# Mixer block with attention, convolution, spatial gating and a gated FFN

A Trainium2 kernel in Tile, and a series of changes to it. Each change is traced through the code, then its result is given.

The kernel splits the fp32 operands of its projections into an F32R high part and a remainder, and forms each of their products from three matmuls that accumulate in the PSUM tags `mm` and `zz`. Attention heads, convolution and gating are Python generators that `Issue` interleaves with the projections; scalar compute instructions are kept in program order, and Tile supplies the semaphores and slots. After `w_out`, the gate and up projections use a seven-product block scheme: `UNITS` has 616 entries with index 14·g + 2·i + q, and `make_sum` and `make_split` run six and four units ahead of `product`. `build_a` and `build_b` turn the residual `x1` into the right-hand operands `R`, which live in `act2`, in freed `act` slots and in a last pool. `gate_out` and `up_out` form the gated product, store it in `t_dram`, and the final stage reads it back for `w_down` and the last norm.

## The inputs

The reference program's inputs, by name, type and shape:

~~~text
x: float32 [1, 512, 2048]
mix_norm: float32 [1, 2048]
w_in: float32 [1, 2048, 5120]
conv_w: float32 [1, 31, 512]
conv_b: float32 [1, 512]
conv_ln_g: float32 [1, 512]
conv_ln_b: float32 [1, 512]
sg_v_norm: float32 [1, 512]
sg_w: float32 [1, 4, 128, 128]
sg_b: float32 [1, 4, 128]
merge_norm: float32 [1, 2048]
w_out: float32 [1, 2048, 2048]
ffn_norm: float32 [1, 2048]
w_gate: float32 [1, 2048, 5632]
w_up: float32 [1, 2048, 5632]
ffn_conv_w: float32 [1, 3, 5632]
ffn_conv_b: float32 [1, 5632]
w_down: float32 [1, 5632, 2048]
final_norm: float32 [2048]
~~~

## The kernel

This version passes the check below.

~~~python
import math
from contextlib import ExitStack
import concourse.bass as bass
import concourse.tile as tile
from concourse import mybir
from concourse.masks import make_identity
from concourse._compat import with_exitstack
F32 = mybir.dt.float32
F32R = mybir.dt.float32r
AF = mybir.ActivationFunctionType
ALU = mybir.AluOpType
P = 128
S = 512
D = 2048
KT = D // P
NT = S // P
DFF = 5632
NF = DFF // P
SBW = 1024
O_K, O_V, O_CV, O_SG = 1024, 2048, 3072, 4096
CVW = 512
SGW = 512
TAPS = 31
EPS = 1e-6
SLACK = 1.0
GELU_C = math.sqrt(2.0 / math.pi)
class Issue:
    RATE = {"scalar": (0.2, 0.00083), "vector": (0.12, 0.00104), "gpsimd": (0.15, 0.0012)}
    OPS = {
        ("vector", "tensor_copy"): 0.00052, ("vector", "reciprocal"): 0.0064,
        ("gpsimd", "tensor_tensor"): 0.0024, ("scalar", "copy"): 0.00083,
    }
    def __init__(self, tc):
        nc = tc.nc
        self.tc = tc
        self.now = self.clock = 0.0
        self.free = {"scalar": 0.0, "vector": 0.0, "gpsimd": 0.0}
        self.tasks = []
        self.seq = 0
        self.scalar = _Engine(self, nc.scalar, "scalar")
        self.vector = _Engine(self, nc.vector, "vector")
        self.gpsimd = _Engine(self, nc.gpsimd, "gpsimd")
    def spawn(self, gen, delay=0.0):
        self.seq += 1
        self.tasks.append([self.now + delay, self.seq, gen])
    def _step(self, t):
        self.now = t[0]
        try:
            d = next(t[2])
            t[0] = self.now + max(d, 0.05)
        except StopIteration:
            self.tasks.remove(t)
        self.now = self.clock
    def pe(self, us):
        self.clock += us
        self.now = self.now + us
    def tick(self):
        self.now = self.clock
        while self.tasks:
            t = min(self.tasks, key=lambda t: (t[0], t[1]))
            if t[0] > self.clock:
                return
            self._step(t)
    def need(self, cond):
        while not cond():
            t = min(self.tasks, key=lambda t: (t[0], t[1]))
            self.clock = max(self.clock, t[0])
            self._step(t)
class _Engine:
    def __init__(self, issue, eng, name):
        self.issue, self.eng, self.name = issue, eng, name
    def __getattr__(self, op):
        f = getattr(self.eng, op)
        def call(*a, **k):
            out = k["out"] if "out" in k else a[0]
            n = 1
            for d in out.shape[1:]:
                n *= d
            fix, per = Issue.RATE[self.name]
            per = Issue.OPS.get((self.name, op), per)
            i = self.issue
            i.free[self.name] = max(i.free[self.name], i.now) + fix + per * n
            ins = f(*a, **k)
            if self.name == "scalar":
                i.tc.keep_in_program_order(ins)
            return i.free[self.name] - i.now + 0.1
        return call
@with_exitstack
def trunk_kernel(
    ctx: ExitStack,
    tc: tile.TileContext,
    x, mix_norm, w_in, conv_w, conv_b, conv_ln_g, conv_ln_b, sg_v_norm, sg_w, sg_b,
    merge_norm, w_out, ffn_norm, w_gate, w_up, ffn_conv_w, ffn_conv_b, w_down, final_norm,
    out,
):
    nc = tc.nc
    x, out = x[0], out[0]
    w_in, w_out, w_gate, w_up, w_down = w_in[0], w_out[0], w_gate[0], w_up[0], w_down[0]
    iss = Issue(tc)
    act_, vec, pool = iss.scalar, iss.vector, iss.gpsimd
    const = ctx.enter_context(tc.tile_pool(name="const", bufs=1))
    up_stage, mix_stage, gating_stage = ExitStack(), ExitStack(), ExitStack()
    act = up_stage.enter_context(tc.tile_pool(name="act", bufs=32))
    wp = mix_stage.enter_context(tc.tile_pool(name="wp", bufs=3))
    sb = gating_stage.enter_context(tc.tile_pool(name="sb", bufs=1))
    dram = ctx.enter_context(tc.tile_pool(name="dram", bufs=1, space=bass.MemoryType.DRAM))
    psum = ctx.enter_context(tc.tile_pool(name="psum", bufs=1, space=bass.MemoryType.PSUM))
    NS2K = 39
    def s2k(name, dt=F32):
        return sb.tile([P, S], dt, tag="s2k", bufs=NS2K, name=name)
    def mm(name):
        return psum.tile([P, S], F32, tag="mm", bufs=4, name=name)
    def zz(name):
        return psum.tile([P, S], F32, tag="zz", bufs=4, name=name)
    zfree = [4]
    def zget(name):
        while zfree[0] == 0:
            yield 0.3
        zfree[0] -= 1
        return zz(name)
    def zput():
        zfree[0] += 1
    def act_tile(name):
        return act.tile([P, S], F32R, tag="act", name=name)
    def matmul(o, lhsT, rhs, start, stop, f32=False):
        n = 1
        for d in rhs.shape[1:]:
            n *= d
        iss.pe(max(0.00042 * n * (4 if f32 else 1), 0.43 if f32 else 0.109))
        return nc.tensor.matmul(o, lhsT=lhsT, rhs=rhs, start=start, stop=stop, skip_group_check=True)
    def transpose(o, in_, identity):
        iss.pe(0.107)
        nc.tensor.transpose(out=o, in_=in_, identity=identity)
    def exp_ln_table():
        iss.free["scalar"] = max(iss.free["scalar"], iss.now) + 2.6
        tc.keep_in_program_order(nc.scalar.preload_act_table_set("natural_log_exp_and_others"))
    exp_ln_table()
    ident = const.tile([P, P], F32, name="ident")
    make_identity(nc, ident)
    rows_m = const.tile([16, P], F32, name="rows_m")
    nc.scalar.dma_start(out=rows_m, in_=mix_norm[0].rearrange("(k p) -> k p", p=P))
    def columns(rows, n, name):
        ps = zz(f"ps_{name}")
        transpose(ps[:, 0:n], rows, ident[0:n, 0:n])
        t = const.tile([P, n], F32, name=name)
        vec.tensor_copy(t, ps[:, 0:n])
        return t
    cols_m = columns(rows_m, 16, "cols_m")
    def gcol(i):
        return cols_m[:, i : i + 1] if i < 16 else cols_a[:, i - 16 : i - 15]
    ones_f = const.tile([P, P], F32, name="ones_f")
    pool.memset(ones_f, 1.0)
    neghalf = const.tile([P, 1], F32, name="neghalf")
    pool.memset(neghalf, -0.5)
    eps_t = const.tile([P, 1], F32, name="eps_t")
    pool.memset(eps_t, EPS)
    def wcols(src, c0, n=KT):
        return [(src, 4 * q, 4, c0, 256) for q in range(n // 4)]
    SB_KT = list(range(8))
    OUT_ORDER = list(range(8, 12)) + SB_KT + list(range(12, 16))
    plan = []
    for half in range(2):
        plan += wcols(w_in, O_CV + 256 * half) + wcols(w_in, O_CV + CVW + 256 * half)
    for g in range(4):
        for o in (O_V, 0, O_K):
            plan += wcols(w_in, o + 256 * g)
    for i in (2, 3, 0, 1):
        plan += wcols(w_in, O_SG + 256 * i)
    for nb in range(4):
        plan += [(w_out, OUT_ORDER[2 * i], 2, nb * S, S) for i in range(KT // 2)]
    NG = NF // 4
    last_plan = len(plan)
    raws, halves = {}, {}
    wpos = [0]
    def w_load(i):
        if i < len(plan):
            src, k0, nk, c0, ncol = plan[i]
            raws[i] = wp.tile([P, nk, ncol], F32, tag="raw", bufs=3, name="w_raw")
            nc.sync.dma_start(
                out=raws[i],
                in_=src[k0 * P : (k0 + nk) * P, c0 : c0 + ncol].rearrange("(k p) c -> p k c", p=P),
            )
    def split(hi, lo, src, hi_eng=None, lo_eng=None):
        if hi_eng is None:
            act_.copy(hi, src)
        else:
            hi_eng.tensor_copy(hi, src)
        return (lo_eng or vec).tensor_tensor(out=lo, in0=src, in1=hi.bitcast(F32), op=ALU.subtract)
    def w_split(j):
        i, s = divmod(j, 2)
        if i >= len(plan):
            return
        nk, ncol = plan[i][2] // 2, plan[i][4]
        hi = wp.tile([P, nk, ncol], F32R, tag="whi", bufs=4, name="w_hi")
        lo = wp.tile([P, nk, ncol], F32R, tag="wlo", bufs=4, name="w_lo")
        iss.now -= 1.5
        split(hi, lo, raws[i][:, s * nk : (s + 1) * nk, :])
        iss.now += 1.5
        halves[j] = (hi, lo)
        if s == 1:
            del raws[i]
            w_load(i + 3)
    def w_next():
        j = wpos[0]
        wpos[0] += 1
        return halves.pop(j)
    def w_ahead():
        if wpos[0] + 2 < 2 * last_plan:
            w_split(wpos[0] + 2)
    def mm3(o, lh, ll, rh, rl, first, last):
        matmul(o, lh, rh, first, False)
        matmul(o, lh, rl, False, False)
        return matmul(o, ll, rh, False, last)
    def proj_t(h, hook=None):
        banks = [mm("pt") for _ in range(2)]
        for kt in range(KT):
            kk = kt % 2
            if kk == 0:
                hi, lo = w_next()
            for m in range(2):
                cs = slice(m * P, (m + 1) * P)
                mm3(banks[m], hi[:, kk, cs], lo[:, kk, cs], h[kt][0], h[kt][1], kt == 0, kt == KT - 1)
                if m == 0:
                    iss.tick()
            if kk == 0:
                w_ahead()
            if hook:
                hook(kt)
            iss.tick()
        return banks
    def proj_n(h):
        banks = [mm("pn") for _ in range(2)]
        for kt in range(KT):
            kk = kt % 2
            if kk == 0:
                hi, lo = w_next()
            for tt in range(NT):
                ts_ = slice(tt * P, (tt + 1) * P)
                half = (tt % 2) * 256
                mm3(
                    banks[tt // 2][:, half : half + 256],
                    h[kt][0][:, ts_], h[kt][1][:, ts_], hi[:, kk, :], lo[:, kk, :],
                    kt == 0 and tt % 2 == 0, kt == KT - 1,
                )
                if tt == 1:
                    iss.tick()
            if kk == 0:
                w_ahead()
            iss.tick()
        return banks
    def rows_by_weight(banks, lhs, first, last, tick=True):
        hi, lo = w_next()
        for tt in range(NT):
            ts_ = slice(tt * P, (tt + 1) * P)
            end = mm3(banks[tt], lhs[0][:, ts_], lhs[1][:, ts_], hi[:, 0, :], lo[:, 0, :], first, last)
            if tt == 1:
                w_ahead()
                iss.tick()
        iss.tick()
        return end
    def rstd_cols(out_, in_, n):
        pool.tensor_scalar(out=out_, in0=in_, scalar1=1.0 / n, scalar2=EPS, op0=ALU.mult, op1=ALU.add)
        return pool.tensor_tensor(out=out_, in0=out_, in1=neghalf.to_broadcast(list(out_.shape)), op=ALU.pow)
    def rstd_wide(out_, ms):
        act_.activation(out_, ms, AF.Ln, bias=eps_t)
        yield act_.activation(out_, out_, AF.Exp, scale=-0.5)
        t = s2k("newton")
        yield pool.tensor_tensor(out=t, in0=out_, in1=out_, op=ALU.mult)
        w = vec.scalar_tensor_tensor(out=t, in0=ms, scalar=EPS, in1=t, op0=ALU.add, op1=ALU.mult)
        yield w
        zput()
        pool.tensor_scalar(out=t, in0=t, scalar1=-0.5, scalar2=1.5, op0=ALU.mult, op1=ALU.add)
        yield pool.tensor_tensor(out=out_, in0=out_, in1=t, op=ALU.mult)
    def pool_copy(out_, in_):
        return pool.tensor_scalar(out=out_, in0=in_, scalar1=1.0, scalar2=0.0, op0=ALU.mult, op1=ALU.add)
    def token_stats(name, junk_tile):
        ssq = const.tile([P, NT, 4], F32, name=f"ssq_{name}")
        rs = const.tile([P, NT], F32, name=f"rstd_{name}")
        def add(tt, b, src):
            act_.activation(junk_tile(), src, AF.Square, accum_out=ssq[:, tt, b : b + 1])
            return ssq[:, tt, b : b + 1]
        def finish_(tt):
            acc = ssq[:, tt, :]
            pool.tensor_tensor(out=acc[:, 0:2], in0=acc[:, 0:2], in1=acc[:, 2:4], op=ALU.add)
            pool.tensor_tensor(out=acc[:, 0:1], in0=acc[:, 0:1], in1=acc[:, 1:2], op=ALU.add)
            rstd_cols(rs[:, tt : tt + 1], acc[:, 0:1], D)
        return rs, add, finish_
    def token_row(rs, name):
        ps = zz("ps_row")
        for tt in range(NT):
            dg = const.tile([P, P], F32, tag="diag", bufs=2, name="diag")
            pool.tensor_scalar(
                out=dg, in0=ident, scalar1=rs[:, tt : tt + 1], scalar2=0.0, op0=ALU.mult, op1=ALU.add
            )
            matmul(ps[:, tt * P : (tt + 1) * P], ones_f, dg, True, True, f32=True)
        r = const.tile([P, S], F32, name=f"row_{name}")
        vec.tensor_copy(r, ps)
        return r
    def load_transposed(parts_, b, tag_fn, g0):
        res = []
        for c in range(4):
            ps = tag_fn("ps_tr")
            for tt in range(NT):
                transpose(ps[:, tt * P : (tt + 1) * P], parts_[tt][:, c * P : (c + 1) * P], ident)
            hi, lo = act_tile("hT_hi"), act_tile("hT_lo")
            g = gcol(g0 + 4 * b + c)
            act_.activation(hi, ps, AF.Copy, scale=g)
            vec.scalar_tensor_tensor(
                out=lo, in0=ps, scalar=g, in1=hi.bitcast(F32), op0=ALU.mult, op1=ALU.subtract
            )
            res.append((hi, lo))
        return res
    xblk = []
    for b in range(4):
        xblk.append([s2k(f"x_{b}_{tt}") for tt in range(NT)])
        for tt in range(NT):
            nc.sync.dma_start(out=xblk[b][tt], in_=x[tt * P : (tt + 1) * P, b * S : (b + 1) * S])
        if b < 3:
            w_load(b)
    rows_a = const.tile([48, P], F32, name="rows_a")
    for i, v in enumerate((merge_norm, ffn_norm)):
        nc.sync.dma_start(out=rows_a[16 * i : 16 * i + 16, :], in_=v[0].rearrange("(k p) -> k p", p=P))
    for i, v in enumerate((conv_b, conv_ln_g, conv_ln_b, sg_v_norm)):
        nc.sync.dma_start(out=rows_a[32 + 4 * i : 36 + 4 * i, :], in_=v[0].rearrange("(k p) -> k p", p=P))
    rows_c = const.tile([TAPS * 4, P], F32, name="rows_c")
    nc.sync.dma_start(out=rows_c, in_=conv_w[0].rearrange("k (c p) -> (k c) p", p=P))
    rows_f = [const.tile([2 * NF, P], F32, name=f"rows_f{i}") for i in range(2)]
    nc.sync.dma_start(out=rows_f[0], in_=ffn_conv_w[0, 0:2].rearrange("k (c p) -> (k c) p", p=P))
    nc.sync.dma_start(out=rows_f[1][0:NF, :], in_=ffn_conv_w[0, 2].rearrange("(c p) -> c p", p=P))
    nc.sync.dma_start(out=rows_f[1][NF : 2 * NF, :], in_=ffn_conv_b[0].rearrange("(c p) -> c p", p=P))
    sgb = const.tile([P, SGW], F32, name="sgb")
    nc.sync.dma_start(out=sgb, in_=sg_b[0].rearrange("h i -> (h i)").partition_broadcast(P))
    hT = load_transposed(xblk[0], 0, zz, 0)
    for j in range(3):
        w_split(j)
    def next_x(kt):
        if kt % 4 == 1 and kt < 12:
            hT.extend(load_transposed(xblk[kt // 4 + 1], kt // 4 + 1, zz, 0))
    cols_a, cols_c, cols_f = None, None, None
    def gains(kt):
        nonlocal cols_a, cols_c, cols_f
        if kt == 0:
            cols_a = columns(rows_a, 48, "cols_a")
            cols_c = columns(rows_c, TAPS * 4, "cols_c")
            cols_f = [columns(rows_f[i], 2 * NF, f"cols_f{i}") for i in range(2)]
    ones128 = const.tile([P, P], F32R, name="ones128")
    pool.tensor_scalar(out=ones128, in0=ones_f, scalar1=1.0 / 128, scalar2=0.0, op0=ALU.mult, op1=ALU.add)
    o64 = s2k("o64")[:, 0:P]
    pool.memset(o64, 0.0)
    pool.memset(o64[0:64, 0:64], 1.0 / 64)
    pool.memset(o64[64:128, 64:128], 1.0 / 64)
    ones64 = const.tile([P, P], F32R, name="ones64")
    pool_copy(ones64, o64)
    tri_f = s2k("tri_f")[:, 0:P]
    pool.memset(tri_f, -1.0)
    nc.gpsimd.affine_select(
        out=tri_f, in_=tri_f, pattern=[[-1, P]], base=0, channel_multiplier=1,
        compare_op=ALU.is_ge, fill=0.0,
    )
    tri = const.tile([P, P], F32R, name="tri")
    pool_copy(tri, tri_f)
    mask_f = s2k("mask_f")[:, 0 : 3 * P]
    pool.memset(mask_f, 0.0)
    nc.gpsimd.affine_select(
        out=mask_f[:, 0 : 2 * P].rearrange("p (n c) -> p n c", n=2),
        in_=mask_f[:, 0 : 2 * P].rearrange("p (n c) -> p n c", n=2),
        pattern=[[0, 2], [1, P]], base=0, channel_multiplier=-1, compare_op=ALU.is_gt, fill=-1e30,
    )
    mask = const.tile([P, 3 * P], F32R, name="mask")
    pool_copy(mask, mask_f)
    ident_r = const.tile([P, P], F32R, name="ident_r")
    pool_copy(ident_r, ident)
    negones = const.tile([P, P], F32R, name="negones")
    pool.tensor_scalar(out=negones, in0=ones_f, scalar1=-1.0, scalar2=0.0, op0=ALU.mult, op1=ALU.add)
    rstd1, add1, fin1 = token_stats("x", lambda: s2k("junk"))
    row1 = [None]
    def stats_x():
        for tt in range(NT):
            for b in range(4):
                add1(tt, b, xblk[b][tt])
                yield 0.7
            fin1(tt)
        yield 2.0
        row1[0] = token_row(rstd1, "x")
    iss.spawn(stats_x())
    Yn = [None] * KT
    def col_sum(o, ones, t):
        hi, lo = s2k("cs_hi", F32R), s2k("cs_lo", F32R)
        yield split(hi, lo, t, hi_eng=vec) + SLACK
        matmul(o, ones, hi, True, False)
        matmul(o, ones, lo, False, True)
        yield 0.2
    def finish(kt, Y, ones):
        sq = s2k("sq")
        yield act_.activation(sq, Y, AF.Square)
        ss = yield from zget("ss")
        yield from col_sum(ss, ones, sq)
        yield from rstd_wide(sq, ss)
        yn = s2k("Yn")
        yield vec.scalar_tensor_tensor(
            out=yn, in0=Y, scalar=gcol(16 + kt), in1=sq, op0=ALU.mult, op1=ALU.mult
        )
        Yn[kt] = yn
    def conv_tile(ct, h):
        acc = s2k("cv_acc")
        def tap(k):
            return cols_c[:, 4 * k + ct : 4 * k + ct + 1]
        yield vec.tensor_scalar(
            out=acc, in0=h, scalar1=tap(TAPS - 1), scalar2=gcol(48 + ct), op0=ALU.mult, op1=ALU.add
        )
        for k in range(TAPS - 2, -1, -1):
            sh = TAPS - 1 - k
            yield vec.scalar_tensor_tensor(
                out=acc[:, sh:S], in0=h[:, 0 : S - sh], scalar=tap(k), in1=acc[:, sh:S], op0=ALU.mult, op1=ALU.add
            )
        return acc
    def conv_norm(acc):
        mu = yield from zget("mu")
        yield from col_sum(mu, ones64, acc)
        w = vec.tensor_tensor(out=acc, in0=acc, in1=mu, op=ALU.subtract)
        yield w
        zput()
        sq = s2k("cv_sq")
        yield act_.activation(sq, acc, AF.Square)
        var = yield from zget("var")
        yield from col_sum(var, ones64, sq)
        yield from rstd_wide(sq, var)
        yield pool.tensor_tensor(out=acc, in0=acc, in1=sq, op=ALU.mult)
    conv_in, conv_out = [], []
    def conv_worker():
        for ct in range(4):
            while len(conv_in) <= ct:
                yield 1.0
            acc = yield from conv_tile(ct, conv_in[ct])
            yield from conv_norm(acc)
            conv_out.append(acc)
        for ct in range(4):
            w = act_.activation(
                conv_out[ct], conv_out[ct], AF.Silu, bias=gcol(56 + ct), scale=gcol(52 + ct)
            )
        exp_ln_table()
        yield w
        for ct in range(4):
            yield from finish(8 + ct, conv_out[ct], ones64)
    def glu(a, s):
        for m in range(2):
            w = act_.activation(s[m], s[m], AF.Sigmoid)
        exp_ln_table()
        yield w
        for m in range(2):
            yield pool.tensor_tensor(out=a[m], in0=a[m], in1=s[m], op=ALU.mult)
            conv_in.append(a[m])
    iss.spawn(conv_worker())
    def by_row(banks, name):
        res = [s2k(name) for _ in banks]
        for m, t in enumerate(res):
            w = vec.tensor_tensor(out=t, in0=banks[m], in1=row1[0], op=ALU.mult)
        return res, w
    for half in range(2):
        banks = proj_t(hT, next_x if half == 0 else None)
        if half == 0:
            gains(0)
            iss.need(lambda: row1[0] is not None)
        a_sb, _ = by_row(banks, "cv_a")
        g_sb, w = by_row(proj_t(hT), "cv_g")
        iss.spawn(glu(a_sb, g_sb), w)
    def evac_v(banks):
        tiles = []
        for tt in range(NT):
            vf = sb.tile([P, 256], F32, tag="vf", bufs=2, name="vf")
            src = banks[tt // 2][:, (tt % 2) * 256 : (tt % 2) * 256 + 256]
            act_.activation(vf, src, AF.Copy, scale=rstd1[:, tt : tt + 1])
            v = sb.tile([P, 4, 2, 64], F32R, tag="v", bufs=8, name="v")
            vfr = vf.rearrange("p (h d) -> p h d", h=4)
            act_.copy(v[:, :, 0, :], vfr)
            vec.tensor_tensor(out=v[:, :, 1, :], in0=vfr, in1=v[:, :, 0, :].bitcast(F32), op=ALU.subtract)
            tiles.append(v)
        return tiles
    HALF = [(slice(0, 64), slice(64, 128)), (slice(64, 128), slice(0, 64))]
    heads_in = []
    def stack_q(f, i):
        a, b = HALF[i]
        qt = s2k("qt", F32R)
        yield act_.copy(qt[a, :], f[a, :])
        yield vec.tensor_tensor(out=qt[b, :], in0=f[a, :], in1=qt[a, :].bitcast(F32), op=ALU.subtract)
        return qt
    def stack_k(f, i):
        a, b = HALF[i]
        k1, k2 = s2k("k1", F32R), s2k("k2", F32R)
        yield act_.copy(k1[a, :], f[a, :])
        pool_copy(k1[b, :], k1[a, :].bitcast(F32))
        yield vec.tensor_tensor(out=k2[a, :], in0=f[a, :], in1=k1[a, :].bitcast(F32), op=ALU.subtract)
        yield pool_copy(k2[b, :], k2[a, :].bitcast(F32)) + SLACK
        return k1, k2
    def stack_group(qf, kf, v):
        for hl in range(4):
            q = yield from stack_q(qf[hl // 2], hl % 2)
            k = yield from stack_k(kf[hl // 2], hl % 2)
            heads_in.append((q, k, v))
            while len(heads_in) > started[0] + 1:
                yield 1.0
    started, merged = [0], [0]
    SEGS = {"C": ((3, 0, 256), (2, 256, 256)), "B": ((1, 0, 128),), "A": ((0, 0, 0),)}
    REAL = {"C": slice(128, 512), "B": slice(0, 384), "A": slice(0, 512)}
    class Head:
        pass
    def scores(hd, bank):
        z = hd.z[bank] = yield from zget("z_" + bank)
        for n, (j, c, t0) in enumerate(SEGS[bank]):
            ks = slice(j * P, (j + 1) * P)
            o = z[:, c : c + S - t0]
            matmul(o, hd.k[0][:, ks], hd.q[:, t0:S], n == 0, False)
            matmul(o, hd.k[1][:, ks], hd.q[:, t0:S], False, False)
        c = REAL[bank].start
        matmul(z[:, c : c + 256], ident_r, mask[:, 0:256] if bank == "C" else mask[:, 128:384], False, False)
    def add_later(hd, bank, e):
        if bank == "C":
            o, prev, real = e[:, 384:512], e[:, 128:256], slice(256, 512)
        else:
            o, prev, real = e[:, 128:384], hd.sp["C"][:, 256:512], slice(0, 384)
        yield vec.tensor_tensor(out=o, in0=o, in1=prev, op=ALU.add)
        sh, sl = s2k("lt_hi", F32R), s2k("lt_lo", F32R)
        yield split(sh[:, real], sl[:, real], e[:, real]) + SLACK
        hd.later = (sh, sl)
        hd.summed.append(bank)
    def bank_chain(hd, bank):
        yield from scores(hd, bank)
        z, segs, real = hd.z[bank], SEGS[bank], REAL[bank]
        yield 0.2
        e = s2k("e")
        act_.activation(e[:, real], z[:, real], AF.Abs)
        act_.activation(e[:, real], e[:, real], AF.Exp, scale=-1.0)
        yield act_.activation(e[:, real], e[:, real], AF.Ln, bias=1.0)
        yield vec.scalar_tensor_tensor(
            out=e[:, real], in0=z[:, real], scalar=0.0, in1=e[:, real], op0=ALU.max, op1=ALU.add
        )
        sh, sl = s2k("sp_hi", F32R), s2k("sp_lo", F32R)
        if bank == "C":
            pool.memset(sh[:, 0:P].bitcast(F32), 0.0)
            pool.memset(sl[:, 0:P].bitcast(F32), 0.0)
        yield act_.copy(sh[:, real], e[:, real])
        w = vec.tensor_tensor(out=sl[:, real], in0=e[:, real], in1=sh[:, real].bitcast(F32), op=ALU.subtract)
        yield w + SLACK
        while len(hd.summed) < "CBA".index(bank):
            yield 0.3
        for part in (sh, sl):
            for j, c, t0 in segs:
                w = S - t0
                matmul(z[:, c : c + w], tri, part[:, c : c + w], False, False)
        c, w, c0 = {"C": (256, 256, 0), "B": (128, 256, 256), "A": (128, 384, 0)}[bank]
        for part in (sh, sl) if bank == "C" else hd.later:
            matmul(z[:, c : c + w], negones, part[:, c0 : c0 + w], False, False)
        hd.sp[bank] = e
        if bank != "A":
            iss.spawn(add_later(hd, bank, e))
        yield 0.2
        wt = s2k("w")
        hd.exps += 1
        w = act_.activation(wt[:, real], z[:, real], AF.Exp)
        yield w
        zput()
        wh, wl = s2k("wt_hi", F32R), s2k("wt_lo", F32R)
        if bank == "C":
            pool.memset(wh[:, 0:P].bitcast(F32), 0.0)
            pool.memset(wl[:, 0:P].bitcast(F32), 0.0)
        yield split(wh[:, real], wl[:, real], wt[:, real], hi_eng=vec) + SLACK
        if bank == "C":
            hd.av = yield from zget("av")
        while hd.av is None:
            yield 0.3
        for pi, part in enumerate((wh, wl)):
            for n, (j, c, t0) in enumerate(segs):
                matmul(
                    hd.av[:, t0:S], hd.v[j][:, hd.h % 4].rearrange("p a d -> p (a d)"), part[:, c : c + S - t0],
                    bank == "C" and n == 0 and pi == 0, False,
                )
        hd.done += 1
    ypairs = {}
    def merge_av(hd):
        while hd.done < 3:
            yield 0.3
        if hd.h % 2 == 0:
            ypairs[hd.h // 2] = s2k("ypair")
        y = ypairs[hd.h // 2]
        a, b = HALF[hd.h % 2]
        yield 0.2
        yield act_.copy(y[a, :], hd.av[b, :])
        w = vec.tensor_tensor(out=y[a, :], in0=y[a, :], in1=hd.av[a, :], op=ALU.add)
        merged[0] += 1
        yield w
        zput()
        if hd.h % 2 == 1:
            yield from finish(hd.h // 2, y, ones64)
    def attention_worker():
        for h in range(16):
            while len(heads_in) <= h:
                yield 1.0
            started[0] += 1
            hd = Head()
            hd.h, (hd.q, hd.k, hd.v) = h, heads_in[h]
            hd.z, hd.sp, hd.exps, hd.done, hd.av, hd.summed = {}, {}, 0, 0, None, []
            for i, bank in enumerate("CBA"):
                iss.spawn(bank_chain(hd, bank), 1.4 * i)
            iss.spawn(merge_av(hd), 1.0)
            while hd.av is None:
                yield 0.3
    iss.spawn(attention_worker())
    for g in range(4):
        banks = proj_n(hT)
        iss.need(lambda: merged[0] >= 4 * (g - 1))
        v = evac_v(banks)
        banks = proj_t(hT)
        qf = [s2k("q_f") for _ in range(2)]
        for m in range(2):
            vec.scalar_tensor_tensor(
                out=qf[m], in0=banks[m], scalar=0.125, in1=row1[0], op0=ALU.mult, op1=ALU.mult
            )
        kf, w = by_row(proj_t(hT), "k_f")
        iss.spawn(stack_group(qf, kf, v), w)
    wst = const.tile([P, 4, P], F32, name="wst")
    wraw = s2k("wraw")
    nc.scalar.dma_start(out=wraw.rearrange("p (h j) -> p h j", h=4), in_=sg_w[0].rearrange("h i j -> i h j"))
    def gate_weights():
        yield 6.0
        ps = yield from zget("ps_ws")
        for h in range(4):
            transpose(ps[:, h * P : (h + 1) * P], wraw[:, h * P : (h + 1) * P], ident)
        yield 0.2
        w = vec.tensor_copy(wst, ps.rearrange("p (h i) -> p h i", h=4))
        yield w
        zput()
        pool.memset(wst[64:128, :, 0:64], 0.0)
    iss.spawn(gate_weights())
    mixed = [None] * 4
    def gate_v(half):
        st = sb.tile([P, NT, 2], F32, tag="sgst", bufs=2, name="sgst")
        for tt in range(NT):
            dst = vn[tt][:, 256 * half : 256 * half + 256]
            for i in range(2):
                junk = sb.tile([P, P], F32, tag="sgj", bufs=2, name="sgj")
                w = act_.activation(junk, dst[:, i * P : (i + 1) * P], AF.Square, accum_out=st[:, tt, i : i + 1])
        yield w
        yield rstd_cols(st, st, P)
        for tt in range(NT):
            for i in range(2):
                sl = vn[tt][:, (2 * half + i) * P : (2 * half + i + 1) * P]
                w = vec.tensor_scalar(out=sl, in0=sl, scalar1=st[:, tt, i : i + 1], scalar2=None, op0=ALU.mult)
            yield w
        for h in (2 * half, 2 * half + 1):
            mx = yield from zget("mixed")
            for n in range(NT):
                matmul(
                    mx[:, n * P : (n + 1) * P], vn[n][:, h * P : (h + 1) * P], wst[:, h, :], True, True, f32=True
                )
            yield 0.2
            Y = s2k("sg_y")
            w = vec.scalar_tensor_tensor(
                out=Y.rearrange("p (n i) -> p n i", n=NT), in0=mx.rearrange("p (n i) -> p n i", n=NT),
                scalar=gcol(60 + h), in1=sgb[:, None, h * P : (h + 1) * P].to_broadcast([P, NT, P]),
                op0=ALU.mult, op1=ALU.add,
            )
            yield w
            zput()
            mixed[h] = Y
    def gate_u(half, u):
        for i in range(2):
            h = 2 * half + i
            while mixed[h] is None:
                yield 0.3
            yield vec.tensor_tensor(out=mixed[h], in0=mixed[h], in1=u[i], op=ALU.mult)
            iss.spawn(finish(12 + h, mixed[h], ones128))
    vn = [s2k("sg_v") for _ in range(NT)]
    for half in range(2):
        banks = proj_n(hT)
        for tt in range(NT):
            dst = vn[tt][:, 256 * half : 256 * half + 256]
            src = banks[tt // 2][:, (tt % 2) * 256 : (tt % 2) * 256 + 256]
            w = act_.activation(dst, src, AF.Gelu_apprx_tanh, scale=rstd1[:, tt : tt + 1])
        exp_ln_table()
        iss.spawn(gate_v(half), w)
    yT = {}
    def out_operand(kt):
        iss.need(lambda: Yn[kt] is not None)
        hi, lo = act_tile("yT_hi"), act_tile("yT_lo")
        split(hi, lo, Yn[kt])
        yT[kt] = (hi, lo)
    def first_operands(kt):
        if kt in (4, 7, 10, 13):
            out_operand(OUT_ORDER[len(yT)])
    for half in range(2):
        u, _ = by_row(proj_t(hT, first_operands if half else None), "sg_u")
        for t in u:
            w = act_.activation(t, t, AF.Gelu_apprx_tanh)
        exp_ln_table()
        iss.spawn(gate_u(half, u), w)
    rstd2, add2, fin2 = token_stats("x1", lambda: tmp("junk"))
    x1 = [[None] * NT for _ in range(4)]
    x1_dram = [[dram.tile([P, S], F32, name=f"x1_{nb}_{tt}") for tt in range(NT)] for nb in range(4)]
    def right_pool(stage, name, **k):
        return stage.enter_context(tc.tile_pool(name=name, bufs=1, side="right", reuse_waits="tile", **k))
    x1_stage = ExitStack()
    def open_up_stage():
        nonlocal tmp_pool, raw_pool, x1_pool, act2
        gating_stage.close()
        tmp_pool = right_pool(up_stage, "tmp")
        raw_pool = right_pool(up_stage, "raw")
        act2 = right_pool(up_stage, "act2")
        x1_pool = right_pool(x1_stage, "x1")
    tmp_pool = raw_pool = x1_pool = act2 = None
    def tmp(name):
        return tmp_pool.tile([P, S], F32, tag="tmp", bufs=12, name=name)
    groups = [(w, 256 * fp) for fp in range(NF // 2) for w in (w_gate, w_up)]
    blk = {}
    def blk_load(g):
        if g < len(groups):
            src, c0 = groups[g]
            for h in range(2):
                for q in range(2):
                    t = raw_pool.tile([P, 4, 256], F32, tag="raw", bufs=6, name="b_raw")
                    k0 = (8 * h + 4 * q) * P
                    nc.sync.dma_start(
                        out=t, in_=src[k0 : k0 + 4 * P, c0 : c0 + 256].rearrange("(k p) c -> p k c", p=P)
                    )
                    blk[g, h, q] = t
    HT = S // 2
    R, fa, late = {}, {}, [0]
    def r_tile(name, first=False):
        if first:
            return act2.tile([P, S], F32R, tag="ra", bufs=16, name=name)
        late[0] += 1
        if late[0] <= 32:
            return act_tile(name)
        return act2b.tile([P, S], F32R, tag="rb", bufs=8, name=name)
    def turned(kt, tag_fn, name):
        ps = tag_fn("ps_tr")
        for tt in range(NT):
            transpose(ps[:, tt * P : (tt + 1) * P], x1[kt // 4][tt][:, (kt % 4) * P : (kt % 4 + 1) * P], ident)
        f = tmp(name)
        act_.activation(f, ps, AF.Copy, scale=gcol(32 + kt))
        return f
    def halves_of(t):
        return t[:, 0:HT], t[:, HT:S]
    def build_a(j, tag_fn):
        fa[j] = f = turned(j, tag_fn, "f_a")
        hi, lo = r_tile("ra_hi", True), r_tile("ra_lo", True)
        f0, f1 = halves_of(f)
        for at, name in enumerate(("R11", "T1")):
            if at:
                vec.tensor_tensor(out=f0, in0=f1, in1=f0, op=ALU.subtract)
            h, l = halves_of(hi)[at], halves_of(lo)[at]
            split(h, l, f0)
            R[name, j] = (h, l)
    def build_b(j, tag_fn):
        f, t = turned(j + 8, tag_fn, "f_b"), tmp("t_b")
        t1, r12 = halves_of(fa.pop(j))
        r21, r22 = halves_of(f)
        t2, t3 = halves_of(t)
        hi, lo = r_tile("rb_hi"), r_tile("rb_lo")
        split(hi, lo, f)
        R["R21", j], R["R22", j] = zip(halves_of(hi), halves_of(lo))
        pool.tensor_tensor(out=t3, in0=r22, in1=r12, op=ALU.subtract)
        vec.tensor_tensor(out=t2, in0=r22, in1=t1, op=ALU.subtract)
        hi, lo = r_tile("rc_hi"), r_tile("rc_lo")
        split(hi, lo, t)
        R["T2", j], R["T3", j] = zip(halves_of(hi), halves_of(lo))
        vec.tensor_tensor(out=r21, in0=r21, in1=t2, op=ALU.subtract)
        h, l = halves_of(r_tile("rd"))
        split(h, l, r21)
        R["T4", j] = (h, l)
    WHEN = {1: {3: 0, 6: 1, 9: 2, 12: 3}, 2: {3: 4, 6: 5, 9: 6, 12: 7}, 3: {6: 0, 9: 1, 12: 2, 14: 3}}
    for nb in range(4):
        tag_fn, other = (mm, zz) if nb % 2 == 0 else (zz, mm)
        banks = [tag_fn("po") for _ in range(NT)]
        for n, kt in enumerate(OUT_ORDER):
            if nb == 0 and n + 4 < KT:
                out_operand(OUT_ORDER[n + 4])
            rows_by_weight(banks, yT[kt], n == 0, n == KT - 1)
            if nb == 0 and n == KT - 5:
                open_up_stage()
            if n in WHEN.get(nb, ()):
                (build_b if nb == 3 else build_a)(WHEN[nb][n], other)
            if n == KT - 5:
                for tt in range(NT):
                    x1[nb][tt] = x1_pool.tile([P, S], F32, tag="x1", bufs=8, name="x1")
                    nc.sync.dma_start(out=x1[nb][tt], in_=x[tt * P : (tt + 1) * P, nb * S : (nb + 1) * S])
        for tt in range(NT):
            vec.tensor_tensor(out=x1[nb][tt], in0=x1[nb][tt], in1=banks[tt], op=ALU.add)
            add2(tt, nb, x1[nb][tt])
            nc.sync.dma_start(out=x1_dram[nb][tt], in_=x1[nb][tt])
        if nb == 2:
            blk_load(0)
    mix_stage.close()
    sp = up_stage.enter_context(tc.tile_pool(name="split", bufs=1, reuse_waits="tile"))
    SEQ = (
        ("L11", "R11"), ("S1", "T1"), ("L12", "R21"), ("S3", "T3"), ("S2", "T2"), ("S4", "R22"), ("L22", "T4"),
    )
    UNITS = [(g, i, q) for g in range(len(groups)) for i in range(7) for q in range(2)]
    sums, parts = {}, {}
    def raw_block(g, name, q):
        return blk[g, int(name[2]) - 1, q][:, :, (int(name[1]) - 1) * P : int(name[1]) * P]
    def operand(g, name, q):
        return raw_block(g, name, q) if name[0] == "L" else sums[g, name, q]
    SUMS = {
        "S1": ("L21", "L22", ALU.add), "S3": ("L11", "L21", ALU.subtract),
        "S2": ("S1", "L11", ALU.subtract), "S4": ("L12", "S2", ALU.subtract),
    }
    def make_sum(n):
        g, i, q = UNITS[n]
        name = SEQ[i][0]
        if name in SUMS:
            a, b, op = SUMS[name]
            if g == 1 and name == "S1":
                t = tmp("b_sum").rearrange("p (k c) -> p k c", k=4)
            else:
                t = sp.tile([P, 4, P], F32, tag="sum", bufs=5, name="b_sum")
            pool.tensor_tensor(out=t, in0=operand(g, a, q), in1=operand(g, b, q), op=op)
            sums[g, name, q] = t
    def make_split(n):
        g, i, q = UNITS[n]
        if i == 0 and q == 0 and g > 0:
            blk_load(g + 1)
        hi = sp.tile([P, 4, P], F32R, tag="bhi", bufs=5, name="b_hi")
        lo = sp.tile([P, 4, P], F32R, tag="blo", bufs=4, name="b_lo")
        src = operand(g, SEQ[i][0], q)
        if SEQ[i][0] in SUMS:
            hp = zz("b_hp").rearrange("p (k c) -> p k c", k=4)
            act_.copy(hi, src)
            act_.copy(hp.bitcast(F32R), src)
            vec.tensor_tensor(out=lo, in0=src, in1=hp, op=ALU.subtract)
        else:
            split(hi, lo, src)
        parts[n] = (hi, lo)
    def fcol(k, f):
        return cols_f[k // 2][:, (k % 2) * NF + f : (k % 2) * NF + f + 1]
    t_dram = [dram.tile([P, S], F32, name=f"t_{f}") for f in range(NF)]
    sil = {}
    def gate_out(f, c):
        vec.tensor_tensor(out=c, in0=c, in1=row2, op=ALU.mult)
        s = tmp("ff_c")
        act_.activation(s, c, AF.Identity, bias=fcol(3, f), scale=fcol(2, f))
        for k in (1, 0):
            sh = 2 - k
            vec.scalar_tensor_tensor(
                out=s[:, sh:S], in0=c[:, 0 : S - sh], scalar=fcol(k, f), in1=s[:, sh:S],
                op0=ALU.mult, op1=ALU.add,
            )
        act_.activation(s, s, AF.Silu)
        pool.tensor_tensor(out=s, in0=s, in1=row2, op=ALU.mult)
        sil[f] = s
    def up_out(f, c):
        pool.tensor_tensor(out=c, in0=c, in1=sil.pop(f), op=ALU.mult)
        nc.sync.dma_start(out=t_dram[f], in_=c)
    AHEAD, SUM_AHEAD = 4, 6
    banks_of, outs_of = {}, {}
    def product(n):
        g, i, q = UNITS[n]
        if g not in banks_of:
            b1, b2 = mm("pt"), mm("pt")
            banks_of[g] = (*halves_of(b1), *halves_of(b2))
            outs_of[g] = (tmp("ff_g0"), tmp("ff_g1"))
        X, Y, Z1, Z2 = banks_of[g]
        acc = (X, Z1, Y, Z2, X, Z1, Z2)[i]
        hi, lo = parts.pop(n)
        for kk in range(4):
            rh, rl = R[SEQ[i][1], 4 * q + kk]
            mm3(acc, hi[:, kk, :], lo[:, kk, :], rh, rl, i < 2 and q == 0 and kk == 0, q == 1 and kk == 3)
        if q == 0:
            return
        (c11, c12), (c21, c22) = (halves_of(c) for c in outs_of[g])
        f0 = 2 * (g // 2)
        out_fn = gate_out if g % 2 == 0 else up_out
        if i == 2:
            act_.copy(c11, X)
            vec.tensor_tensor(out=c11, in0=c11, in1=Y, op=ALU.add)
        elif i == 3:
            vec.tensor_copy(c22, Z1)
            vec.tensor_tensor(out=c22, in0=c22, in1=Z2, op=ALU.add)
        elif i == 4:
            u_of[g] = tmp("ff_u")[:, 0:HT]
            act_.copy(u_of[g], X)
            vec.tensor_tensor(out=c22, in0=c22, in1=u_of[g], op=ALU.add)
        elif i == 5:
            vec.tensor_tensor(out=c12, in0=u_of[g], in1=Z1, op=ALU.add)
            out_fn(f0, outs_of[g][0])
        elif i == 6:
            vec.tensor_tensor(out=c21, in0=u_of[g], in1=Z2, op=ALU.add)
            out_fn(f0 + 1, outs_of[g][1])
    u_of = {}
    order = list(range(len(UNITS)))
    order[:28] = [*range(0, 4), *range(14, 18), *range(4, 14), *range(18, 28)]
    for n in range(SUM_AHEAD):
        make_sum(order[n])
    blk_load(1)
    for n in range(AHEAD):
        make_split(order[n])
    for j in range(4, 8):
        build_b(j, zz)
        if j == 5:
            x1_stage.close()
            act2b = right_pool(up_stage, "act2b")
    for tt in range(NT):
        fin2(tt)
    row2 = token_row(rstd2, "x1")
    for n, u in enumerate(order):
        if n + SUM_AHEAD < len(order):
            make_sum(order[n + SUM_AHEAD])
        if n + AHEAD < len(order):
            make_split(order[n + AHEAD])
        product(u)
    up_stage.close()
    d_stage = ctx.enter_context(ExitStack())
    dp = d_stage.enter_context(tc.tile_pool(name="down", bufs=1, reuse_waits="tile"))
    dplan = [(f, nb) for kg in range(4) for nb in range(4) for f in range(10 * kg, 10 * kg + 10, 2)]
    dplan += [(f, nb) for nb in range(4) for f in (40, 42)]
    n_steps = 2 * 16 * 5
    raw_d, halves_d, t_parts = {}, {}, {}
    def dn_load(i):
        if i < len(dplan):
            f, nb = dplan[i]
            raw_d[i] = dp.tile([P, 2, S], F32, tag="raw", bufs=4, name="w_raw")
            nc.sync.dma_start(
                out=raw_d[i],
                in_=w_down[f * P : (f + 2) * P, nb * S : (nb + 1) * S].rearrange("(k p) c -> p k c", p=P),
            )
    def big(name):
        return dp.tile([P, S], F32R, tag="big", bufs=52, name=name)
    def dn_split(j):
        i, s = divmod(j, 2)
        if i >= len(dplan):
            return
        if j < n_steps:
            hi = dp.tile([P, S], F32R, tag="whi", bufs=4, name="w_hi")
            lo = dp.tile([P, S], F32R, tag="wlo", bufs=4, name="w_lo")
        else:
            hi, lo = big("w_hi"), big("w_lo")
        split(hi, lo, raw_d[i][:, s, :])
        halves_d[j] = (hi, lo)
        if s == 1:
            del raw_d[i]
            dn_load(i + 4)
    t_raw = {}
    def t_load(f):
        if f < NF:
            t_raw[f] = dp.tile([P, S], F32, tag="t_raw", bufs=4, name="t_raw")
            nc.sync.dma_start(out=t_raw[f], in_=t_dram[f])
    def t_split(f):
        if f < NF:
            hi, lo = big("t_hi"), big("t_lo")
            split(hi, lo, t_raw.pop(f))
            t_parts[f] = (hi, lo)
            t_load(f + 4)
    for f in range(4):
        t_load(f)
        dn_load(f)
    t_next = 0
    for _ in range(4):
        t_split(t_next)
        t_next += 1
    for j in range(3):
        dn_split(j)
    x1 = [[dp.tile([P, S], F32, name=f"x2_{nb}_{tt}") for tt in range(NT)] for nb in range(4)]
    j = 0
    n_last = n_steps
    for kg in range(4):
        for nb in range(4):
            banks = [(mm if nb % 2 else zz)("pd") for _ in range(NT)]
            if kg == 0:
                for tt in range(NT):
                    nc.sync.dma_start(out=x1[nb][tt], in_=x1_dram[nb][tt])
            for f in range(10 * kg, 10 * kg + 10):
                if t_next < min(NF, 10 * kg + 24) and (t_next < 10 * kg + 10 or j % 2 == 0):
                    t_split(t_next)
                    t_next += 1
                if j + 3 < n_steps:
                    dn_split(j + 3)
                elif n_last < 2 * len(dplan):
                    dn_split(n_last)
                    n_last += 1
                hi, lo = halves_d.pop(j)
                j += 1
                for tt in range(NT):
                    ts_ = slice(tt * P, (tt + 1) * P)
                    th, tl = t_parts[f]
                    mm3(banks[tt], th[:, ts_], tl[:, ts_], hi, lo, f == 10 * kg, f == 10 * kg + 9)
            for tt in range(NT):
                vec.tensor_tensor(out=x1[nb][tt], in0=x1[nb][tt], in1=banks[tt], op=ALU.add)
    gain = [dp.tile([P, S], F32, name=f"gain{nb}") for nb in range(4)]
    for nb in range(4):
        nc.sync.dma_start(out=gain[nb], in_=final_norm[nb * S : (nb + 1) * S].partition_broadcast(P))
    rstd3, add3, _ = token_stats("o", lambda: dp.tile([P, S], F32, tag="junk", bufs=2, name="junk"))
    ms3 = const.tile([P, NT, 4], F32, name="ms3")
    for tt in range(NT):
        ts_ = slice(tt * P, (tt + 1) * P)
        for nb in range(4):
            bank = mm("pl") if tt % 2 == 0 else zz("pl")
            for f in range(4):
                while n_last <= min(n_steps + 4 * nb + f + 3, n_steps + 15):
                    dn_split(n_last)
                    n_last += 1
                hi, lo = halves_d[n_steps + 4 * nb + f]
                th, tl = t_parts[NF - 4 + f]
                mm3(bank, th[:, ts_], tl[:, ts_], hi, lo, f == 0, f == 3)
            o = x1[nb][tt]
            vec.tensor_tensor(out=o, in0=o, in1=bank, op=ALU.add)
            ss = add3(tt, nb, o)
            pool.tensor_scalar(
                out=ms3[:, tt, nb : nb + 1], in0=ss, scalar1=1.0 / D,
                scalar2=ms3[:, tt, nb - 1 : nb] if nb else EPS, op0=ALU.mult, op1=ALU.add,
            )
            vec.tensor_tensor(out=o, in0=o, in1=gain[nb], op=ALU.mult)
        r = rstd3[:, tt : tt + 1]
        pool.tensor_tensor(out=r, in0=ms3[:, tt, 3:4], in1=neghalf, op=ALU.pow)
        for nb in range(4):
            o = x1[nb][tt]
            if nb % 2 == 0:
                vec.tensor_scalar(out=o, in0=o, scalar1=r, scalar2=None, op0=ALU.mult)
            else:
                act_.activation(o, o, AF.Copy, scale=r)
            nc.sync.dma_start(out=out[ts_, nb * S : (nb + 1) * S], in_=o)
_INS = ['x', 'mix_norm', 'w_in', 'conv_w', 'conv_b', 'conv_ln_g', 'conv_ln_b', 'sg_v_norm', 'sg_w', 'sg_b',
        'merge_norm', 'w_out', 'ffn_norm', 'w_gate', 'w_up', 'ffn_conv_w', 'ffn_conv_b', 'w_down', 'final_norm']
_OUTS = [((1, 512, 2048), 'float32')]
def kernel(**inputs):
    import numpy as _np
    import concourse.bacc as _bacc
    import concourse.tile as _tile
    from concourse import mybir as _mybir
    from concourse.bass_utils import run_bass_kernel_spmd as _run
    nc = _bacc.Bacc("TRN2", target_bir_lowering=False, num_devices=1)
    arrays, args = {}, []
    for name in _INS:
        a = _np.ascontiguousarray(inputs[name])
        arrays[f"in_{name}_dram"] = a
        args.append(nc.dram_tensor(f"in_{name}_dram", a.shape, _mybir.dt.from_np(a.dtype), kind="ExternalInput").ap())
    for i, (shape, dtype) in enumerate(_OUTS):
        dt = _mybir.dt.from_np(_np.dtype(dtype))
        args.append(nc.dram_tensor(f"out_{i}_dram", shape, dt, kind="ExternalOutput").ap())
    with _tile.TileContext(nc) as tc:
        trunk_kernel(tc, *args)
    r = _run(nc, [arrays], core_ids=[0])
    got = tuple(r.results[0][f"out_{i}_dram"] for i in range(len(_OUTS)))
    return got[0]
~~~

## The check

Each version is built for the chip and then run in the instruction-level simulator with its race detector on. The run must end, and the outputs must be finite and agree with the reference within bounds. A version can fail by a data race (a PSUM bank conflict among them), a semaphore race, a deadlock, NaN or inf, wrong values, a read of memory that it has not written, or a refusal by the build. The simulator fills memory that was never written with NaN and refuses most reads of bytes that still belong to an earlier tile. Tile gives a tile its slot at its first write; tiles of one tag take their slots in the order in which the code first writes them, while other ready work may be reordered; a deadlock over slots is found when the kernel is built.

## Change 1, to the kernel above

~~~diff
--- before.py
+++ after.py
@@ -705,7 +705,7 @@
         tmp_pool = right_pool(up_stage, "tmp")
         raw_pool = right_pool(up_stage, "raw")
         act2 = right_pool(up_stage, "act2")
-        x1_pool = right_pool(x1_stage, "x1")
+        x1_pool = right_pool(up_stage, "x1")
     tmp_pool = raw_pool = x1_pool = act2 = None
     def tmp(name):
         return tmp_pool.tile([P, S], F32, tag="tmp", bufs=12, name=name)
@@ -730,7 +730,7 @@
         late[0] += 1
         if late[0] <= 32:
             return act_tile(name)
-        return act2b.tile([P, S], F32R, tag="rb", bufs=8, name=name)
+        return x1_pool.tile([P, S], F32R, tag="x1", bufs=8, name=name)
     def turned(kt, tag_fn, name):
         ps = tag_fn("ps_tr")
         for tt in range(NT):
~~~

The change enters `x1_pool` on `up_stage` instead of `x1_stage` and makes `r_tile`, past its first 32 late tiles, use tag `x1` of that pool instead of `act2b`. Two things are to be checked: whether every read of `x1[2]` and `x1[3]` is issued before a late `r_tile` tile needs its slot, and whether the eight `x1` slots hold all late tiles that stay live.

Tag `x1` serves sixteen residual tiles on eight slots, so `x1[2]` and `x1[3]` are the last residual holders. Each `build_b` asks `r_tile` for five tiles. Six calls use 30, so j = 6 takes two more from `act` and numbers 33 to 35 from `x1`, and j = 7 takes 36 to 40. The last reads of `x1[2]` are `add2`, the DMA to `x1_dram` and `turned` for kt 8 to 11, all issued by the end of block 3, which opens four slots for 33 to 36. Tile 37 is `rb_lo` of j = 7, first written in `split(hi, lo, f)`. Its source `f` comes from kt 15 in the same call, the last read of `x1[3]` in the code. No late tile waits on a read that stands behind it.

The live late tiles number 40 − 32 = 8, equal to `bufs=8`. F32 and F32R tiles both take 2 KiB a partition. `x1_stage.close()` now closes nothing, `act2b` receives no tile, and `x1_pool` keeps its 16 KiB.

Verdict: it passes the check.

Result: the version passed the check.

## Change 2, to the kernel above

~~~diff
--- before.py
+++ after.py
@@ -767,7 +767,7 @@
         h, l = halves_of(r_tile("rd"))
         split(h, l, r21)
         R["T4", j] = (h, l)
-    WHEN = {1: {3: 0, 6: 1, 9: 2, 12: 3}, 2: {3: 4, 6: 5, 9: 6, 12: 7}, 3: {6: 0, 9: 1, 12: 2, 14: 3}}
+    WHEN = {1: {3: 0, 6: 1, 9: 2, 12: 3}, 2: {3: 4, 6: 5, 9: 6, 12: 7}, 3: {2: 0, 5: 1, 8: 2, 11: 3}}
     for nb in range(4):
         tag_fn, other = (mm, zz) if nb % 2 == 0 else (zz, mm)
         banks = [tag_fn("po") for _ in range(NT)]
~~~

The change moves the four `build_b` calls of the last `w_out` column block from steps 6, 9, 12 and 14 to steps 2, 5, 8 and 11. Two things are to be checked: whether the `act` slots that each `build_b` takes held `yT` tiles whose last `rows_by_weight` has been issued, and whether `x1[2]` and an `mm` bank are available to `turned` at the earlier steps.

Tag `act` has 32 slots, all held by the sixteen `yT` pairs when block 3 of `w_out` starts. In the loop body `rows_by_weight` stands before the `WHEN` test, and in block 3 each step issues the last matmuls on its pair. After steps 2, 5, 8 and 11, the pairs read for the last time number 3, 6, 9 and 12, which is 6, 12, 18 and 24 slots. Each `build_b` takes five tiles, so the running need is 5, 10, 15 and 20. Every slot waits only on instructions already issued.

`x1[2]` gets its final value in the `ALU.add` loop that ends block 2, and kt 8 to 11 read only those tiles. Block 2 accumulates in the four `mm` banks and block 3 in `zz`. The same adds are the last readers of the `mm` banks, so `other` finds them free, and each `turned` uses one. `x1[3]` is loaded at step 11, after that step's `build_b`, in slots of `x1[1]`, whose `build_a` reads ended in block 2.

Verdict: it passes the check.

Result: the version passed the check.

## Change 3, to the kernel above

~~~diff
--- before.py
+++ after.py
@@ -837,17 +837,23 @@
     def gate_out(f, c):
         vec.tensor_tensor(out=c, in0=c, in1=row2, op=ALU.mult)
         s = tmp("ff_c")
+        yield
         act_.activation(s, c, AF.Identity, bias=fcol(3, f), scale=fcol(2, f))
+        yield
         for k in (1, 0):
             sh = 2 - k
             vec.scalar_tensor_tensor(
                 out=s[:, sh:S], in0=c[:, 0 : S - sh], scalar=fcol(k, f), in1=s[:, sh:S],
                 op0=ALU.mult, op1=ALU.add,
             )
+            yield
+        yield
         act_.activation(s, s, AF.Silu)
+        yield
         pool.tensor_tensor(out=s, in0=s, in1=row2, op=ALU.mult)
         sil[f] = s
     def up_out(f, c):
+        yield
         pool.tensor_tensor(out=c, in0=c, in1=sil.pop(f), op=ALU.mult)
         nc.sync.dma_start(out=t_dram[f], in_=c)
     AHEAD, SUM_AHEAD = 4, 6
@@ -881,11 +887,16 @@
             vec.tensor_tensor(out=c22, in0=c22, in1=u_of[g], op=ALU.add)
         elif i == 5:
             vec.tensor_tensor(out=c12, in0=u_of[g], in1=Z1, op=ALU.add)
-            out_fn(f0, outs_of[g][0])
+            out_steps.append(out_fn(f0, outs_of[g][0]))
         elif i == 6:
             vec.tensor_tensor(out=c21, in0=u_of[g], in1=Z2, op=ALU.add)
-            out_fn(f0 + 1, outs_of[g][1])
+            out_steps.append(out_fn(f0 + 1, outs_of[g][1]))
     u_of = {}
+    out_steps = []
+    def run_steps():
+        for st in list(out_steps):
+            if next(st, st) is st:
+                out_steps.remove(st)
     order = list(range(len(UNITS)))
     order[:28] = [*range(0, 4), *range(14, 18), *range(4, 14), *range(18, 28)]
     for n in range(SUM_AHEAD):
@@ -907,6 +918,9 @@
         if n + AHEAD < len(order):
             make_split(order[n + AHEAD])
         product(u)
+        run_steps()
+    while out_steps:
+        run_steps()
     up_stage.close()
     d_stage = ctx.enter_context(ExitStack())
     dp = d_stage.enter_context(tc.tile_pool(name="down", bufs=1, reuse_waits="tile"))
~~~

The change turns `gate_out` and `up_out` into generators that `product` appends to `out_steps`, advanced one step per unit by `run_steps` and drained after the loop. Two things are to be checked: whether `sil[f]` is set before the matching `up_out` pops it, and whether the twelve `tmp` slots suffice, in first-write order, for the tiles that the delayed steps keep live.

A `gate_out` generator passes six `yield`s, so `sil[f] = s` runs on the seventh `next`; `up_out` pops on its second. `run_steps` gives each pending generator one `next` per unit. Group 0 appends at positions 15 and 17, so `sil` is set at 21 and 23. Group 1 appends at 25 and 27 and pops at 26 and 28. In later pairs the matching appends lie 14 units apart: set at +6, popped at +15. `while out_steps:` finishes the last `up_out` before any `t_load`.

A `tmp` slot is taken at first write. Group 1's two `S1` sums are last read by `make_sum` at n = 16 and 17, and at position 13 they stand with `ff_g0`, `ff_g1` and `ff_u`: five slots. During an up group the two `ff_c` tiles stand with its `ff_g0`, `ff_g1` and `ff_u`: five again. A pair's last `up_out` step falls on the first unit of the next pair, whose first `ff_g0` write comes five units later. Five stays below `bufs=12`, so no first write waits on a step behind it.

Verdict: it passes the check.

Result: the version passed the check.

## Change 4, on top of change 3

~~~diff
--- before.py
+++ after.py
@@ -698,14 +698,13 @@
     x1_dram = [[dram.tile([P, S], F32, name=f"x1_{nb}_{tt}") for tt in range(NT)] for nb in range(4)]
     def right_pool(stage, name, **k):
         return stage.enter_context(tc.tile_pool(name=name, bufs=1, side="right", reuse_waits="tile", **k))
-    x1_stage = ExitStack()
     def open_up_stage():
         nonlocal tmp_pool, raw_pool, x1_pool, act2
         gating_stage.close()
         tmp_pool = right_pool(up_stage, "tmp")
         raw_pool = right_pool(up_stage, "raw")
         act2 = right_pool(up_stage, "act2")
-        x1_pool = right_pool(x1_stage, "x1")
+        x1_pool = right_pool(up_stage, "x1")
     tmp_pool = raw_pool = x1_pool = act2 = None
     def tmp(name):
         return tmp_pool.tile([P, S], F32, tag="tmp", bufs=12, name=name)
@@ -730,7 +729,7 @@
         late[0] += 1
         if late[0] <= 32:
             return act_tile(name)
-        return act2b.tile([P, S], F32R, tag="rb", bufs=8, name=name)
+        return x1_pool.tile([P, S], F32R, tag="x1", bufs=8, name=name)
     def turned(kt, tag_fn, name):
         ps = tag_fn("ps_tr")
         for tt in range(NT):
@@ -767,7 +766,7 @@
         h, l = halves_of(r_tile("rd"))
         split(h, l, r21)
         R["T4", j] = (h, l)
-    WHEN = {1: {3: 0, 6: 1, 9: 2, 12: 3}, 2: {3: 4, 6: 5, 9: 6, 12: 7}, 3: {6: 0, 9: 1, 12: 2, 14: 3}}
+    WHEN = {1: {3: 0, 6: 1, 9: 2, 12: 3}, 2: {3: 4, 6: 5, 9: 6, 12: 7}, 3: {2: 0, 5: 1, 8: 2, 11: 3}}
     for nb in range(4):
         tag_fn, other = (mm, zz) if nb % 2 == 0 else (zz, mm)
         banks = [tag_fn("po") for _ in range(NT)]
@@ -785,7 +784,8 @@
                     nc.sync.dma_start(out=x1[nb][tt], in_=x[tt * P : (tt + 1) * P, nb * S : (nb + 1) * S])
         for tt in range(NT):
             vec.tensor_tensor(out=x1[nb][tt], in0=x1[nb][tt], in1=banks[tt], op=ALU.add)
-            add2(tt, nb, x1[nb][tt])
+            if nb < 3:
+                add2(tt, nb, x1[nb][tt])
             nc.sync.dma_start(out=x1_dram[nb][tt], in_=x1[nb][tt])
         if nb == 2:
             blk_load(0)
@@ -863,7 +863,6 @@
         if g not in banks_of:
             b1, b2 = mm("pt"), mm("pt")
             banks_of[g] = (*halves_of(b1), *halves_of(b2))
-            outs_of[g] = (tmp("ff_g0"), tmp("ff_g1"))
         X, Y, Z1, Z2 = banks_of[g]
         acc = (X, Z1, Y, Z2, X, Z1, Z2)[i]
         hi, lo = parts.pop(n)
@@ -872,6 +871,10 @@
             mm3(acc, hi[:, kk, :], lo[:, kk, :], rh, rl, i < 2 and q == 0 and kk == 0, q == 1 and kk == 3)
         if q == 0:
             return
+        if i < 2:
+            return
+        if g not in outs_of:
+            outs_of[g] = (tmp("ff_g0"), tmp("ff_g1"))
         (c11, c12), (c21, c22) = (halves_of(c) for c in outs_of[g])
         f0 = 2 * (g // 2)
         out_fn = gate_out if g % 2 == 0 else up_out
@@ -898,26 +901,37 @@
             if next(st, st) is st:
                 out_steps.remove(st)
     order = list(range(len(UNITS)))
-    order[:28] = [*range(0, 4), *range(14, 18), *range(4, 14), *range(18, 28)]
+    order[:28] = [
+        *range(0, 4), *range(14, 18), 4, 6, 18, 20, 5, *range(7, 14), 19, *range(21, 28),
+    ]
+    assert sorted(order[:28]) == list(range(28))
     for n in range(SUM_AHEAD):
         make_sum(order[n])
     blk_load(1)
     for n in range(AHEAD):
         make_split(order[n])
-    for j in range(4, 8):
-        build_b(j, zz)
-        if j == 5:
-            x1_stage.close()
-            act2b = right_pool(up_stage, "act2b")
-    for tt in range(NT):
-        fin2(tt)
-    row2 = token_row(rstd2, "x1")
+    build_b(4, zz)
+    build_b(5, zz)
+    row2 = None
+    def more_rows(n):
+        nonlocal row2
+        if n == 0:
+            build_b(6, zz)
+        elif n == 1:
+            for tt in range(NT):
+                add2(tt, 3, x1[3][tt])
+            build_b(7, zz)
+        elif n == 6:
+            for tt in range(NT):
+                fin2(tt)
+            row2 = token_row(rstd2, "x1")
     for n, u in enumerate(order):
         if n + SUM_AHEAD < len(order):
             make_sum(order[n + SUM_AHEAD])
         if n + AHEAD < len(order):
             make_split(order[n + AHEAD])
         product(u)
+        more_rows(n)
         run_steps()
     while out_steps:
         run_steps()
~~~

The change keeps `x1_pool` open for the late `r_tile` tiles, runs some `build_b` calls earlier and others, with the last `add2` calls and `row2`, inside the product loop, and reorders the first 28 units. Two things are to be checked: whether late tiles take `x1` slots only after their last reads, and whether the new `order` lets `sum` and `raw` slots be freed without a cycle.

Late tiles 33 to 35 belong to `build_b(6, zz)` at n = 0, and 36 to 40 to `build_b(7, zz)` at n = 1. The reads of `x1[2]` all end in block 3, which frees four slots for 33 to 36. `add2(tt, 3, x1[3][tt])` precedes `build_b(7, zz)`, and that call's `turned` precedes its `split` into tile 37. The first place holds.

Tag `sum` is first written by units 2, 3, 6, 20, 7, then 8, because `order` now puts unit 20 ahead of 7. Five tiles fill `bufs=5`. The `S1` tiles 2 and 3 await `S2`, units 8 and 9. The `S3` tiles 6, 20 and 7 await scalar copies, which program order holds behind the split of unit 16. That split needs group 1's `S1`, which reads `blk[1, 1, 0]`, a seventh `raw` tile on six slots. Group 0 keeps four, and group 1's `h` = 0 tiles keep two. `blk[0, 0, 0]` is released by unit 8's `S2`; the other group 0 tiles wait on units 9 to 13, stuck behind 8 or 16. Unit 8 needs a `sum` slot, so the circle is closed.

Verdict: it deadlocks.

Result: the version deadlocked.

~~~text
DeadlockException: Deadlock detected!
Tile b_raw_7777 (needed by I-7778, InstDMACopy from kernel.py::720) is waiting for a slot of tag 'raw' of pool 'raw' (bufs=6); all of that tag's slots are held by b_raw_7353, b_raw_7355, b_raw_7357, b_raw_7359, b_raw_7773, b_raw_7775.
Tile b_sum_8086 (needed by I-8087, InstTensorTensor from kernel.py::83) is waiting for a slot of tag 'sum' of pool 'split' (bufs=5); all of that tag's slots are held by b_sum_7769, b_sum_7771, b_sum_7961, b_sum_7999, b_sum_8066.
If the tiles on a line above must be live at the same time, raise bufs= for their tag or give some of them another tag.
  line 1066, in kernel: with _tile.TileContext(nc) as tc:
~~~

## Change 5, to the kernel above

~~~diff
--- before.py
+++ after.py
@@ -809,10 +809,7 @@
         name = SEQ[i][0]
         if name in SUMS:
             a, b, op = SUMS[name]
-            if g == 1 and name == "S1":
-                t = tmp("b_sum").rearrange("p (k c) -> p k c", k=4)
-            else:
-                t = sp.tile([P, 4, P], F32, tag="sum", bufs=5, name="b_sum")
+            t = sp.tile([P, 4, P], F32, tag="sum", bufs=6, name="b_sum")
             pool.tensor_tensor(out=t, in0=operand(g, a, q), in1=operand(g, b, q), op=op)
             sums[g, name, q] = t
     def make_split(n):
@@ -820,7 +817,7 @@
         if i == 0 and q == 0 and g > 0:
             blk_load(g + 1)
         hi = sp.tile([P, 4, P], F32R, tag="bhi", bufs=5, name="b_hi")
-        lo = sp.tile([P, 4, P], F32R, tag="blo", bufs=4, name="b_lo")
+        lo = sp.tile([P, 4, P], F32R, tag="blo", bufs=5, name="b_lo")
         src = operand(g, SEQ[i][0], q)
         if SEQ[i][0] in SUMS:
             hp = zz("b_hp").rearrange("p (k c) -> p k c", k=4)
~~~

The change puts the `S1` sums of group 1 under tag `sum` instead of `tmp`, and raises `sum` to six buffers and `blo` to five. Two things are to be checked: whether the larger `split` pool fits in SBUF beside the other open pools, and whether the `sum` tiles can be first written in code order while group 1's blocks wait for `raw` slots.

Every tile of `split` is `[P, 4, P]` at four bytes, 2 KiB a partition. With six `sum`, five `bhi` and five `blo` buffers the pool takes 16 × 2 = 32 KiB. Beside it stand `act` with 64 KiB, `tmp` with 24, `raw` with 6 × 4 = 24, `act2` with 32 and `x1` with 16: 160 KiB. The Trainium skill's SBUF page gives about 208 KiB usable per partition, which leaves 48 for `const` and `split`. In `const`, `row_x`, `row_x1`, `sgb` and `wst` take 8 KiB, `mask` 1.5, two `diag` 1, and twelve 128-column tiles such as `ident` and `tri` 6. That is 16.5 KiB before the column tables, so under 31.5 remain and 32 do not fit.

Unit 16, `S1` of group 1, needs `blk[1, 1, 0]`, a seventh `raw` tile on six slots; `blk[0, 0, 0]` is freed by unit 8, which stands behind 16 in tag `sum`. That circle is a second fault. Scheduling starts on leaving the context, while all the pools are closed earlier, by the end of `trunk_kernel`, so the size is met first.

Verdict: the build refuses it.

Result: the version was refused by the build.

~~~text
ValueError: Not enough space for pool "split" with 32 kb per partition, max_allocated=0 in MemoryType.SB. There was 29.5 kb per partition left
  Pool allocated at kernel.py:793
  line 1036, in kernel: trunk_kernel(tc, *args)
~~~

## Change 6, to the kernel above

~~~diff
--- before.py
+++ after.py
@@ -866,6 +866,10 @@
             mm3(acc, hi[:, kk, :], lo[:, kk, :], rh, rl, i < 2 and q == 0 and kk == 0, q == 1 and kk == 3)
         if q == 0:
             return
+        if i < 2:
+            return
+        if g not in outs_of:
+            outs_of[g] = (tmp("ff_g0"), tmp("ff_g1"))
         (c11, c12), (c21, c22) = (halves_of(c) for c in outs_of[g])
         f0 = 2 * (g // 2)
         out_fn = gate_out if g % 2 == 0 else up_out
@@ -881,13 +885,21 @@
             vec.tensor_tensor(out=c22, in0=c22, in1=u_of[g], op=ALU.add)
         elif i == 5:
             vec.tensor_tensor(out=c12, in0=u_of[g], in1=Z1, op=ALU.add)
-            out_fn(f0, outs_of[g][0])
+            out_steps.append(out_fn(f0, outs_of[g][0]))
         elif i == 6:
             vec.tensor_tensor(out=c21, in0=u_of[g], in1=Z2, op=ALU.add)
-            out_fn(f0 + 1, outs_of[g][1])
+            out_steps.append(out_fn(f0 + 1, outs_of[g][1]))
     u_of = {}
+    out_steps = []
+    def run_steps():
+        for st in list(out_steps):
+            if next(st, st) is st:
+                out_steps.remove(st)
     order = list(range(len(UNITS)))
-    order[:28] = [*range(0, 4), *range(14, 18), *range(4, 14), *range(18, 28)]
+    order[:28] = [
+        *range(0, 4), *range(14, 18), 4, 6, 18, 20, 5, *range(7, 14), 19, *range(21, 28),
+    ]
+    assert sorted(order[:28]) == list(range(28))
     for n in range(SUM_AHEAD):
         make_sum(order[n])
     blk_load(1)
~~~

The change reorders the first 28 units, returns early from `product` for `i < 2`, appends the results of `out_fn` to `out_steps`, and defines `run_steps`. Two things are to be checked: whether `gate_out` and `up_out` complete their work without `run_steps` being called, and whether the five `sum` slots and six `raw` slots can be freed in the sequence that the new `order` requires.

`gate_out` and `up_out` contain no `yield` here, so `out_fn(f0, outs_of[g][0])` executes the whole body and returns `None`, which `out_steps.append` stores. Nothing is deferred, and `run_steps` is never called. The early return for `i < 2` skips no branch, since the first one tests `i == 2`. `outs_of[g]` is still set with the banks. The first place holds.

`order` gives tag `sum` the units 2, 3, 6, 20, 7, then 8. The first five occupy `bufs=5`: `S1` of group 0 twice, held for units 8 and 9, and three `S3` tiles, held for their `make_split`. Those scalar copies are kept in program order behind the split of unit 16. Unit 16 adds `L21` and `L22` of group 1, and its `L22` lies in `blk[1, 1, 0]`. The six `raw` slots hold group 0's four tiles and group 1's first two. Unit 8 is the last reader of `blk[0, 0, 0]`, and every other holder needs a unit queued behind 8 or 16. Unit 8 waits for a `sum` slot, the slot for unit 16, unit 16 for the load, and the load for unit 8.

Verdict: it deadlocks.

Result: the version deadlocked.

~~~text
DeadlockException: Deadlock detected!
Tile b_raw_7785 (needed by I-7786, InstDMACopy from kernel.py::721) is waiting for a slot of tag 'raw' of pool 'raw' (bufs=6); all of that tag's slots are held by b_raw_7353, b_raw_7355, b_raw_7357, b_raw_7359, b_raw_7781, b_raw_7783.
Tile b_sum_8094 (needed by I-8095, InstTensorTensor from kernel.py::83) is waiting for a slot of tag 'sum' of pool 'split' (bufs=5); all of that tag's slots are held by b_sum_7777, b_sum_7779, b_sum_7998, b_sum_8038, b_sum_8074.
If the tiles on a line above must be live at the same time, raise bufs= for their tag or give some of them another tag.
  line 1050, in kernel: with _tile.TileContext(nc) as tc:
~~~
